# A change to a kernel

A Trainium2 kernel in Tile. Each change is traced through the code before it is run; then its result is given, and at the end why.

## The inputs

From the reference program:

~~~python
D_MODEL = 1024
BATCH = 1
SEQ = 2048
DEPTH = 1
N_HEADS = 8
HEAD_DIM = 64
N_KV_HEADS = 2
GQA_GROUP = N_HEADS // N_KV_HEADS
ATTN_WIDTH = N_HEADS * HEAD_DIM
WINDOW = 128
BLOCK = 128
CONV_WIDTH = D_MODEL - ATTN_WIDTH
CONV_GROUPS = 8
CONV_K = 3
MIX_WIDTH = ATTN_WIDTH + CONV_WIDTH
KV_WIDTH = N_KV_HEADS * HEAD_DIM
IN_COLS = ATTN_WIDTH + 2 * KV_WIDTH + 3 * CONV_WIDTH
D_FF = 4 * D_MODEL
EPS = 1e-6
NEG_INF = -1e30
kernel_name = "hymba_swa_sink_shortconv_relu2"
_drawn_inputs = setup_inputs
def setup_inputs(seed: int = 0) -> dict:
    key = jax.random.key(seed)
    ks = jax.random.split(key, 14)
    f32 = jnp.float32
    def nrm(k, shape, scale):
        return jax.random.normal(k, shape, f32) * scale
    return {
        "x": nrm(ks[0], (BATCH, SEQ, D_MODEL), 1.0),
        "attn_norm_g": 1.0 + nrm(ks[1], (DEPTH, D_MODEL), 0.02),
        "w_in": nrm(ks[2], (DEPTH, D_MODEL, IN_COLS), D_MODEL ** -0.5),
        "q_norm_g": 1.0 + nrm(ks[3], (DEPTH, HEAD_DIM), 0.02),
        "k_norm_g": 1.0 + nrm(ks[4], (DEPTH, HEAD_DIM), 0.02),
        "sinks": nrm(ks[5], (DEPTH, N_HEADS), 0.5),
        "conv_w": nrm(ks[6], (DEPTH, CONV_K, CONV_WIDTH), CONV_K ** -0.5),
        "attn_out_g": 1.0 + nrm(ks[7], (DEPTH, ATTN_WIDTH), 0.02),
        "conv_out_g": 1.0 + nrm(ks[8], (DEPTH, CONV_WIDTH), 0.02),
        "w_out": nrm(ks[9], (DEPTH, MIX_WIDTH, D_MODEL), MIX_WIDTH ** -0.5),
        "mlp_norm_g": 1.0 + nrm(ks[10], (DEPTH, D_MODEL), 0.02),
        "w_up": nrm(ks[11], (DEPTH, D_MODEL, D_FF), D_MODEL ** -0.5),
        "w_down": nrm(ks[12], (DEPTH, D_FF, D_MODEL), D_FF ** -0.5),
    }
def setup_inputs(seed=0):
    import zlib
    import numpy as np
    out = dict(_drawn_inputs(seed))
    spreads = {}
    factors = {'q_norm_g': 4.636,
     'k_norm_g': 5.784,
     'sinks': 64.0,
     'attn_out_g': 75.3,
     'conv_out_g': 77.999,
     'mlp_norm_g': 14.421}
    for name, (base, spread) in spreads.items():
        noise = np.random.default_rng([zlib.crc32(name.encode()), seed]).standard_normal(out[name].shape)
        drawn = base * np.exp(spread * noise) if base else spread * noise
        out[name] = __import__('jax').numpy.asarray(drawn.astype(out[name].dtype))
    for name, factor in factors.items():
        out[name] = (out[name] * factor).astype(out[name].dtype)
    return out
~~~

## The kernel

This version passes the check below. Parts that the changes do not touch are left out, as marked.

~~~python
# ... lines 1 to 4 stand in the diff
from concourse._compat import with_exitstack
F32 = mybir.dt.float32
F32R = mybir.dt.float32r
BF16 = mybir.dt.bfloat16
I32 = mybir.dt.int32
U16 = mybir.dt.uint16
AF = mybir.ActivationFunctionType
ALU = mybir.AluOpType
AX = mybir.AxisListType
ET = mybir.EngineType
P = 128
D = 1024
S = 2048
KD = D // P
HEADS, KVH, DH = 8, 2, 64
GQ = HEADS // KVH
AW = HEADS * DH
CW = D - AW
NCT = CW // P
DFF = 4 * D
# ... lines 25 to 31 left out
CH = 512
NT = CH // P
NCHUNK = S // CH
NAT, NWOP, NW = 5, 4, 4
ORDER = (1, 2, 6, 5, 3, 7, 4)
ORDER_DOWN = (5, 3, 1, 2, 6, 7, 4)
GOES_ON = (2, 3, 4)
AFTER = {1: 2, 5: 3, 7: 4}
BW = 512
NB = BW // P
BLK = NB * BW
NCG = DFF // (2 * P)
NTB = S // (2 * BW)
FIRST = (1, 6, 2)
START = 4
BUNDLE, PRE, PRE_X = 3, 8, 12
LEAD, LEAD_DOWN = 3, 2
NOP = 10
EARLY = 4
# ... lines 51 to 56 stand in the diff
X_EVERY = 2
# ... lines 58 to 82 stand in the diff
    tc: tile.TileContext,
    x: bass.AP,
    attn_norm_g: bass.AP,
    w_in: bass.AP,
    q_norm_g: bass.AP,
    k_norm_g: bass.AP,
    sinks: bass.AP,
    conv_w: bass.AP,
    attn_out_g: bass.AP,
    conv_out_g: bass.AP,
# ... lines 93 to 97 left out
):
    nc = tc.nc
    xf = x[0]
# ... lines 101 to 104 left out
    both_pool = ctx.enter_context(tc.tile_pool(name="both", bufs=1, reuse_waits="tile"))
    wop_ctx = ExitStack()
    wop_pool = wop_ctx.enter_context(tc.tile_pool(name="wops", bufs=1, reuse_waits="tile"))
    mixers_ctx = ExitStack()
# ... lines 109 to 112 left out
    x1_dram = dram.tile([S, D], F32, name="x1_dram")
# ... lines 114 to 116 left out
    fop_dram = [
        [[dram.tile([P, 2, BW], F32, name=f"fop{tb}_{i}_{g}") for g in range(NCG // 2)] for i in range(len(ORDER))]
        for tb in range(NTB)
    ]
    rs_dram = [dram.tile([CH], F32, name=f"rs_dram{c}") for c in range(NCHUNK)]
    wds_dram = [[dram.tile([P, 2, BW], F32, name=f"wds{g}_{i}") for i in range(2)] for g in range(NCG // 2)]
    def bank(tag, name):
        return psum.tile([P, 512], F32, tag=tag, name=name, bufs=BANKS[tag])
    def row(tag, name, bufs, dt=F32):
        return pool.tile([P, D], dt, tag=tag, name=name, bufs=bufs)
# ... lines 127 to 146 left out
    def rsqrt(dst, ms):
        nc.gpsimd.tensor_scalar(ms, ms, EPS, None, op0=ALU.add)
        nc.gpsimd.tensor_tensor(dst, ms, mhalf[:, : ms.shape[1]], op=ALU.pow)
    stage = [0]
    def ahead(i):
        offset = PRIO[stage[0]][i]
        return tc.high_priority(offset=offset) if offset else nullcontext()
    parts_dram = {}
    n_pieces = [2]
    def raw_part(name):
        return pool.tile([P, 2048], F32, tag="raw", name=name, bufs=2)
    def high_low(c, name):
# ... lines 159 to 162 left out
        if name[2:4] == "wo" and c + 1 == NCHUNK:
            in_raw = name[5] == "1"
        if c and in_raw:
            return [pool.tile([P, 2048], F32R, tag="raw", name=f"{name}_{i}", bufs=2) for i in range(2)]
# ... lines 167 to 173 left out
    def load_raw(src_list, name):
        raw = raw_part(f"raw_{name}")
        for dst, src in src_list(raw):
            nc.sync.dma_start(dst, src)
        return raw
    def weights(src_list, c, name, gains=(None,) * 4):
        if c:
            hl = high_low(c, f"w_{name}{c}")
            with tc.high_priority(offset=100) if name == "wo11" and c + 1 == NCHUNK else nullcontext():
# ... lines 183 to 185 left out
        raw = raws.pop(name, None) or load_raw(src_list, name)
        hl = high_low(c, f"w_{name}")
        with ahead(7):
            for i, g in enumerate(gains):
                r = slice(i * 512, (i + 1) * 512)
                if g is None:
                    nc.scalar.copy(hl[0][:, r], raw[:, r])
                    nc.vector.tensor_tensor(hl[1][:, r], raw[:, r], hl[0][:, r].bitcast(F32), op=ALU.subtract)
                else:
                    nc.scalar.activation(hl[0][:, r], raw[:, r], AF.Copy, scale=g)
                    nc.vector.scalar_tensor_tensor(
                        hl[1][:, r], raw[:, r], g, hl[0][:, r].bitcast(F32), op0=ALU.mult, op1=ALU.subtract
                    )
        keep(hl, name)
        return hl
    def cols256(w, c0, pieces=1):
        def src(raw):
            r3 = raw.rearrange("p (k c) -> p k c", k=KD)
            w3 = w[:, c0 : c0 + 256].rearrange("(k p) c -> p k c", p=P)
            n = KD // pieces
# ... lines 206 to 211 stand in the diff
        last_sum[0] = nc.tensor.matmul(ps, st(1), mv(0), start=False, stop=last).ins
    def norm_stats(xt, name, rs=None, junk=None):
        if junk is None:
            junk = pool.tile([P, CHP], F32, tag="s2", name=f"junk_{name}", bufs=4)
        junk = junk.bitcast(BF16)[:, :D]
        ss = small.tile([P, 1], F32, tag="ss", name=f"ss_{name}", bufs=2)
        nc.scalar.activation(junk, xt, AF.Square, scale=D**-0.5, accum_out=ss)
        if rs is None:
            rs = small.tile([P, 1], F32, tag="rs", name=f"rs_{name}", bufs=2)
        rsqrt(rs, ss)
        return rs
    def scaled(xt, rs, gb):
        nc.vector.scalar_tensor_tensor(xt, xt, rs, gb, op0=ALU.mult, op1=ALU.mult)
    def norm(xt, gb, name):
        scaled(xt, norm_stats(xt, name), gb)
    def raised(xt, dst, name, tag="tr"):
        for k in range(2):
            pt = bank(tag, f"pt_{name}_{k}")
            for j in range(NB):
                r = slice(j * P, (j + 1) * P)
                nc.tensor.transpose(pt[:, r], xt[:, k, r], ident)
            nc.scalar.copy(dst(k), pt)
            yield
    def load_turned(xb, src, r0, jj):
        for pg in range(4):
            rows = src[r0 : r0 + BW].rearrange("(q i) (k c) -> i k q c", i=TS, k=2)
# ... lines 238 to 241 left out
    def turned(xb, k, dst, g, rs_row):
        nc.vector.transpose(dst, xb[:, k * BW : (k + 1) * BW])
        d3, r3 = dst.rearrange("p (t q) -> p t q", t=NT), rs_row.rearrange("p (q t) -> p t q", t=NT)
        nc.vector.scalar_tensor_tensor(d3, d3, g, r3, op0=ALU.mult, op1=ALU.mult)
    def x_put(tb, t, i, b):
        dst = xop_dram[tb][ORDER.index(i)]
        if tb:
            nc.sync.dma_start(dst[:, t * BW : (t + 1) * BW], b)
        else:
            nc.sync.dma_start(
                dst.rearrange("p (h t c) -> p h t c", h=2, t=NB)[:, :, t], b.rearrange("p (h c) -> p h c", h=2)
# ... lines 253 to 257 left out
    def x_blocks():
        for t in range(NT):
            tags = (("xt", 2), ("xt", 2), ("gb", 1), *((("x1", NT),) * 4), ("xt", 2))[2 * t : 2 * t + 2]
            rows = [row(tag, f"xt_m{c}_{t}", bufs) for c, (tag, bufs) in enumerate(tags)]
            for c, xt in enumerate(rows):
                r = (c * NT + t) * P
                nc.sync.dma_start(xt, x1_dram[r : r + P, :])
            for _ in range(X_WAIT):
                yield
            for c, xt in enumerate(rows):
                r = c * NT + t
                with ahead(12):
                    nc.scalar.activation(xt, xt, AF.Copy, scale=rs_x1[:, r : r + 1])
                for k in range(2):
                    with ahead(12), tc.issue_after(last_sum[0]):
                        pt = bank("tr", f"pt_m{c}_{t}_{k}").rearrange("p (j q) -> p j q", j=NB)
                        b = xt[:, k * BW : (k + 1) * BW]
                        for j in range(NB):
                            nc.tensor.transpose(pt[:, j], b[:, j * P : (j + 1) * P], ident)
                        nc.vector.tensor_tensor(
# ... lines 278 to 280 left out
                            op=ALU.mult,
                        )
                    yield
            b11, b21, b12, b22 = (xt[:, k * BW : (k + 1) * BW] for xt in rows for k in range(2))
            for i, b in ((3, b22), (1, b11), (2, b21)):
                x_put(0, t, i, b)
            yield
            for i, dst, a, b in ((5, b11, b12, b11), (7, b12, b22, b12), (6, b22, b22, b11), (4, b21, b21, b22)):
                with ahead(13):
                    nc.vector.tensor_tensor(dst, a, b, op=ALU.subtract)
                    x_put(0, t, i, dst)
                yield
    def gain_row(g, name):
        gb = row("gb", name, 1)
        nc.sync.dma_start(gb, g[0].partition_broadcast(P))
        return gb
# ... lines 297 to 339 stand in the diff
    def pieces(blk):
        return blk.rearrange("p (k c) -> p k c", k=NB)
    def load_op(src, name, raw=None, early=False):
        place, tag, bufs = (both_pool, "w", NW) if early else (ops, "op", NOP)
        op = place.tile([P, 2, 2, BW], F32R, tag=tag, name=f"op_{name}", bufs=bufs)
        if raw is None:
            raw = op[:, 1].bitcast(F32)
            nc.sync.dma_start(flat(raw), flat(src))
        nc.scalar.copy(op[:, 0], raw)
        nc.vector.tensor_tensor(op[:, 1], raw, op[:, 0].bitcast(F32), op=ALU.subtract)
        return op
    def load_x(tb, p):
        src = xop_dram[tb][ORDER.index(p)].rearrange("p (h k c) -> p h k c", h=2, k=2)
        ops_ = [load_op(src[:, h], f"x{tb}_{p}_{h}", early=p in ORDER[:2]) for h in range(2)]
# ... lines 354 to 356 left out
    def load_up(b, n, i, k):
        c0 = (2 * n + i - 1) * P
        nc.sync.dma_start(pieces(b), wu[(k - 1) * BW : k * BW, c0 : c0 + P].rearrange("(k p) c -> p k c", p=P))
    def split_up(blk, name):
        op = wop_pool.tile([P, 2, NB, P], F32R, tag="wop", name=f"wop_{name}", bufs=NWOP)
        hi, lo = (op[:, i].rearrange("p k c -> p (k c)") for i in range(2))
        splits.append(nc.scalar.copy(hi, blk).ins)
        lows.append(nc.vector.tensor_tensor(lo, blk, hi.bitcast(F32), op=ALU.subtract).ins)
# ... lines 365 to 368 left out
    def begin_mlp():
        xops[0, 1] = load_x(0, 1)
        for i, (m, p) in enumerate(early_ups):
            b = pool.tile([P, CHP], F32, tag="s2", name=f"wu_first{i}", bufs=4)[:, :BW]
# ... lines 373 to 375 left out
    raw0 = [raw_part(f"raw_q{half}") for half in range(2)]
    hl0 = [wop_pool.tile([P, 2, AW], F32R, tag="wop", name=f"w_q0_{k}", bufs=NWOP) for k in range(NWOP)]
    hl0 += [row("x1", f"w_q0_{k}", NT, F32R).rearrange("p (i c) -> p i c", i=2) for k in range(NWOP, KD)]
    h = parts(pool, "h", "a0")
    rs0_both = small.tile([P, 2, NT], F32, name="rs0")
    rs0, rs0_2 = rs0_both[:, 0], rs0_both[:, 1]
    g_rows = pool.tile([P, CHP], F32, tag="s2", name="g_rows", bufs=4)[:KD, :P]
    g_in_all = const.tile([P, KD], F32, name="g_in")
    g_in = [g_in_all[:, k : k + 1] for k in range(KD)]
    KH = KD // 2
    by_k = lambda w: w.rearrange("p (k c) -> p k c", k=KH)
# ... lines 387 to 389 left out
    g_cols = const.tile([P, KD], F32, name="g_cols")
# ... lines 391 to 406 left out
    def keep_q(half):
        d = dram.tile([2, P, 2048], F32, name=f"q{half}")
        parts_dram[f"q{half}"] = [d[i] for i in range(2)]
        for k in range(KH):
            nc.sync.dma_start(
                d[:, :, k * AW : (k + 1) * AW].rearrange("i p c -> p i c"), hl0[half * KH + k].bitcast(F32)
            )
    def first_chunk(first):
        x0 = first.tile([P, NT, D], F32, name="x0")
        def load_x0(k, n):
            r = slice(k * P, (k + n) * P)
            nc.sync.dma_start(x0[:, :, r], xf[:CH, r].rearrange("(t p) c -> p t c", p=P))
        def load_w0(k, n):
            nc.sync.dma_start(
                by_k(raw0[k // KH])[:, k % KH : k % KH + n],
                wi[k * P : (k + n) * P, :AW].rearrange("(k p) c -> p k c", p=P),
            )
        def split0(k):
            raw = by_k(raw0[k // KH])[:, k % KH]
            nc.scalar.copy(hl0[k][:, 0], raw)
            nc.vector.tensor_tensor(hl0[k][:, 1], raw, hl0[k][:, 0].bitcast(F32), op=ALU.subtract)
# ... lines 428 to 431 left out
        def moved(k):
# ... lines 433 to 435 left out
            else:
                nc.vector.tensor_scalar(h[0][:, k], pt, g_in[k], None, op0=ALU.mult)
            nc.vector.scalar_tensor_tensor(
                h[1][:, k], pt, g_in[k], h[0][:, k].bitcast(F32), op0=ALU.mult, op1=ALU.subtract
            )
        def product0(k, order):
            for i, t in order:
                a, b = ((0, 0), (0, 1), (1, 0))[i]
                nc.tensor.matmul(
# ... lines 445 to 448 left out
                    stop=k + i == KD + 1,
# ... lines 450 to 457 left out
        for k in range(2, KD, 2):
# ... lines 459 to 466 left out
        pg = bank("tr", "pg")[:, :KD]
        nc.tensor.transpose(pg, g_rows, ident[:KD, :KD])
# ... lines 469 to 471 left out
        pzs = [bank(tag, f"pz0_0_{t}") for t, tag in enumerate(("mm", "mm", "mm", "tr"))]
        for k in range(KD):
# ... lines 474 to 476 left out
            else:
                nc.scalar.copy(hl0[0][:, 0], by_k(raw0[0])[:, 0])
                moved(0)
                nc.vector.tensor_tensor(hl0[0][:, 1], by_k(raw0[0])[:, 0], hl0[0][:, 0].bitcast(F32), op=ALU.subtract)
            if k == KH - 1:
                raw = load_raw(cols256(wi, AW), "qkv2")
            if k == KD - 1:
                raws["wc0"] = load_raw(cols256(wi, O_C), "wc0")
                load_gains(1)
            if k >= KH:
                norm_stats(x0[:, k - KH], f"a0_{k - KH}", rs0[:, k - KH : k - KH + 1])
            if k + 1 < KD:
# ... lines 489 to 494 left out
            if k + 2 < KD:
                turn(k + 2)
        rs0_in = nc.gpsimd.tensor_tensor(rs0_2, rs0, rs0, op=ALU.mult).ins
        hl = high_low(0, "w_qkv2")
        for i in range(4):
            r = slice(i * 512, (i + 1) * 512)
            nc.scalar.copy(hl[0][:, r], raw[:, r])
            nc.vector.tensor_tensor(hl[1][:, r], raw[:, r], hl[0][:, r].bitcast(F32), op=ALU.subtract)
        keep(hl, "qkv2")
        keep_q(0)
        w4 = [w.rearrange("p (k c) -> p k c", k=KD) for w in hl]
        for t in range(NT):
            nc.scalar.activation(z0[t][:, :AW], pzs[t], AF.Copy, scale=rs0[:, t : t + 1])
        for t in range(NT):
            ps = bank("at", f"pz0_1_{t}")[:, :256]
            hk = lambda s, k, t=t: h[s][:, k, t * P : (t + 1) * P]
            for k in range(KD):
                mm3(ps, lambda s, k=k: hk(s, k), lambda s, k=k: w4[s][:, k, :], k == 0, k == KD - 1)
            z_in.append(nc.scalar.activation(z0[t][:, AW:], ps, AF.Copy, scale=rs0[:, t : t + 1]).ins)
# ... lines 514 to 518 left out
    with tc.tile_pool(name="mix_small", bufs=1) as mix_small, tc.tile_pool(name="mix", bufs=1) as mix:
# ... lines 520 to 524 left out
        def project_qkv(c, h, z):
            z += [zrow(f"z{c}_{t}") for t in range(NT)]
            both = [[by_k(w) for w in weights(None, c, f"q{half}")] for half in range(2)]
            w4 = [w.rearrange("p (k c) -> p k c", k=KD) for w in weights(None, c, "qkv2")]
            for pc, t in ((0, 0), (0, 1), (1, 0), (0, 2), (0, 3), (1, 1), (1, 2), (1, 3)):
# ... lines 530 to 532 left out
                wk = (lambda s, k: w4[s][:, k, :]) if pc else (lambda s, k: both[k // (KD // 2)][s][:, k % (KD // 2), :])
                for k in range(KD):
                    mm3(ps, lambda s, k=k: hk(s, k), lambda s, k=k: wk(s, k), k == 0, k == KD - 1)
                    if (k % 2 or not pc) and k < KD - 1:
                        yield
                nc.scalar.copy(z[t][:, pc * AW : pc * AW + n], ps)
                if pc and not t:
                    qk_norm(c * NT, z[0])
                yield
        for i in range(2):
            nc.gpsimd.memset(row("xt", f"xt_first{i}", 2)[:, :1], 0.0)
        nh = HEADS + KVH
        mix_small.tile([P, 8], F32, name="mix_pad")
        def qk_norm(b, zt):
# ... lines 547 to 551 left out
            nc.vector.tensor_reduce(ssq, sq, axis=AX.X, op=ALU.add)
            rq = mix_small.tile([P, nh], F32, tag="rq", name=f"rq_{nm}", bufs=2)
            rsqrt(rq, ssq)
            nc.vector.tensor_tensor(zqk, zqk, rq[:, :, None].to_broadcast([P, nh, DH]), op=ALU.mult)
            for i, (h0, h1) in enumerate(((0, HEADS), (HEADS, nh))):
                nc.vector.tensor_tensor(
                    zqk[:, h0:h1], zqk[:, h0:h1], g_qk[:, i, None, :].to_broadcast([P, h1 - h0, DH]), op=ALU.mult
                )
        def qk_transpose(b, zt):
            nm = f"b{b}"
            own = b % 2
            lo, hi = slice(0, DH), slice(DH, P)
# ... lines 564 to 570 left out
            for i, (a, o) in enumerate(((lo, hi), (hi, lo))):
                nc.scalar.copy(qt[a, :, i, :], p3[a])
                nc.vector.tensor_tensor(qt[o, :, i, :], p3[a], qt[a, :, i, :].bitcast(F32), op=ALU.subtract)
                nc.scalar.copy(kw[a, i, i, own, :], pk[a])
                nc.scalar.copy(kw[o, 1 - i, i, own, :], pk[a])
# ... lines 576 to 580 left out
        def softmax(b, qt):
# ... lines 582 to 585 left out
            for pr in range(HEADS // 2):
# ... lines 587 to 597 left out
                s2 = sc[:, pr * 2 : pr * 2 + 2, :]
                nc.scalar.copy(s2, ps[:, :, own, :])
                for j in range(2):
                    other = ps[:, j, 1 - own, :] if b else neg.to_broadcast([P, P])
                    nc.vector.copy_predicated(s2[:, j, :], later, other)
# ... lines 603 to 611 left out
            nc.vector.tensor_tensor(es, sink, ngm, op=ALU.add)
            nc.scalar.activation(es, es, AF.Exp)
            nc.vector.tensor_tensor(den, den, es, op=ALU.add)
            nc.vector.reciprocal(den, den)
            nc.vector.tensor_tensor(sc, sc, den[:, :, None].to_broadcast([P, HEADS, P]), op=ALU.mult)
            return sc
        def values(b, zt, v_before, sc, n_fill, fill):
            nm = f"b{b}"
            own = b % 2
            def probabilities(kv):
# ... lines 622 to 629 left out
                nc.scalar.copy(p0[:, 0, :], pt)
# ... lines 631 to 645 left out
            def split_values(v, dst, kv):
                vh = dst[:, :, kv, :]
                nc.scalar.copy(vh, v[:, None, :].to_broadcast([P, 2, DH]))
                nc.vector.tensor_tensor(dst[:, 0, 1 - kv, :], v, vh[:, 0, :].bitcast(F32), op=ALU.subtract)
            with ahead(4):
                if b:
                    nc.gpsimd.tensor_tensor(v_diff, zt[:, O_V:O_B], v_before, op=ALU.subtract)
                for kv in range(KVH):
                    zv = zt[:, O_V + kv * DH : O_V + (kv + 1) * DH]
                    split_values(zv, vz[:, own, kv], kv)
                    if b:
                        with tc.issue_after(z_in[-1]) if b < NT else nullcontext():
# ... lines 658 to 663 left out
            for kv in range(KVH):
                with ahead(5):
                    ps = bank("at", f"po_{nm}_{kv}")
                    po.append(ps)
                    n_mm = 2 * len(pps[kv])
                    for i, (part, vs, pp) in enumerate([(pa, vs, p) for vs, p in pps[kv] for pa in range(2)]):
# ... lines 670 to 673 left out
            with ahead(6):
                o = pool.tile([P, CHP], F32, tag="s2", name=f"o_{nm}", bufs=4)[:, :CH]
                for kv in range(KVH):
                    a, z_ = (slice(kv * DH, (kv + 1) * DH), slice((1 - kv) * DH, (2 - kv) * DH))
                    nc.scalar.copy(o[a], po[kv][z_])
                    nc.vector.tensor_tensor(o[a], po[kv][a], o[a], op=ALU.add)
                at = pool.tile([P, 2, NCT, P], F32R, tag="at", name=f"at_{nm}", bufs=NAT)
                ah, al = (at[:, i].rearrange("p i q -> p (i q)") for i in range(2))
                nc.scalar.copy(ah, o)
                nc.vector.tensor_tensor(al, o, ah.bitcast(F32), op=ALU.subtract)
                nc.scalar.activation(o, o, AF.Square)
                nc.vector.tensor_tensor(o[:, : 2 * P], o[:, : 2 * P], o[:, 2 * P :], op=ALU.add)
                nc.vector.tensor_tensor(o[:, :P], o[:, :P], o[:, P : 2 * P], op=ALU.add)
            return at, o
# ... lines 688 to 693 stand in the diff
        def conv_pair(c, h, j, yt, ssc):
            nm = f"c{c}_{j}"
            def group(hl, ps, i):
                w4 = [w.rearrange("p (k c) -> p k c", k=KD) for w in hl]
                for k in range(KD):
                    mm3(
                        ps,
                        lambda s, k=k: w4[s][:, k, i * P : (i + 1) * P],
                        lambda s, k=k: h[s][:, k, :],
                        k == 0,
                        k == KD - 1,
                    )
                    if k < KD - 1:
                        yield
            hl = weights(cols256(wi, O_C + j * 256), c, f"wc{j}")
            gc = []
            for i in range(2):
                ps = bank("mm", f"pc_{nm}_{i}")
                yield from group(hl, ps, i)
                g = pool.tile([P, CHP], F32, tag="s2", name=f"u_{nm}_{i}", bufs=4)
                if c:
                    nc.scalar.copy(g[:, 2 : CH + 2], ps)
                else:
                    nc.vector.tensor_tensor(g[:, 2 : CH + 2], ps, rs0_row, op=ALU.mult)
                gc.append(g)
                yield
            hl = weights(cols256(wi, O_X + j * 256), c, f"wx{j}")
            conv = []
            for i in range(2):
                ct = 2 * j + i
                ps = bank("mm", f"px_{nm}_{i}")
                yield from group(hl, ps, i)
# ... lines 726 to 732 stand in the diff
                    for tap in (1, 2):
                        nc.vector.scalar_tensor_tensor(
                            y, u[:, tap : tap + CH], cw[:, ct, tap : tap + 1], y, op0=ALU.mult, op1=ALU.add
                        )
                conv.append(y)
                yield
            hl = weights(cols256(wi, O_B + j * 256), c, f"wb{j}")
            if not c and not j:
                keep_q(1)
            for i in range(2):
                ct = 2 * j + i
                ps = bank("mm", f"pb_{nm}_{i}")
                yield from group(hl, ps, i)
                y = conv[i]
                with ahead(10):
# ... lines 748 to 754 stand in the diff
                    else:
                        nc.scalar.activation(y, y, AF.Square)
                        nc.vector.tensor_tensor(ssc, ssc, y, op=ALU.add)
                yield
        ahead_parts = {}
        def out_weights(c, half, dh):
            cs = slice(dh * 512, (dh + 1) * 512)
            def src(raw):
                r3 = raw.rearrange("p (i c) -> p i c", i=NCT)
                if half:
# ... lines 765 to 772 left out
            gains = [g_y[:, half, i : i + 1] for i in range(NCT)]
            return weights(src, c, f"wo{half}{dh}", gains=gains)
        def out_projection(c, half, ys, rs, x1):
            for dh in range(2):
                cs = slice(dh * 512, (dh + 1) * 512)
                hi_first = dh and not half and c + 1 == NCHUNK
                hl = ahead_parts.pop((half, dh), None) or out_weights(c, half, dh)
                if half and dh and c + 1 == NCHUNK:
# ... lines 781 to 783 left out
                if half and not dh:
                    order = sorted(order, key=lambda x: (x[0] == NT - 1, x[1] == NCT - 1))
                pss = {}
                for t, i in order:
                    if not i:
                        pss[t] = bank("mm", f"pout{c}_{half}_{dh}_{t}")
                    ps = pss[t]
                    def y(s, i=i, t=t):
                        return ys[i][:, s, t * P : (t + 1) * P] if half else ys[t][:, s, i, :]
                    if hi_first and t == 0:
                        sums = [(a, 0, k) for k in range(NCT) for a in range(2)] + [(0, 1, k) for k in range(NCT)]
                        for n in range(3 * i, 3 * i + 3):
                            a, s, k = sums[n]
                            nc.tensor.matmul(
                                ps, ys[t][:, a, k, :], w4[s][:, k, :], start=n == 0, stop=n + 1 == len(sums)
                            )
                    else:
                        mm3(ps, y, lambda s, i=i: w4[s][:, i, :], i == 0, i == NCT - 1)
# ... lines 802 to 807 stand in the diff
                        )
                        if dh and not half:
                            r = (c * NT + t) * P
                            eng = nc.gpsimd if c + 1 == NCHUNK else nc.sync
                            eng.dma_start(x1_dram[r : r + P, :], x1[t])
                            if c + 1 < NCHUNK:
                                norm_stats(x1[t], f"m{c}_{t}", rs_x1[:, c * NT + t : c * NT + t + 1])
                                if t + 1 == NT and c == NCHUNK - 2:
                                    rs_out(c)
                    yield
        def besides(c, before, h, yt, rc, x1, h_next, z_next):
# ... lines 819 to 828 stand in the diff
            for t in range(NT):
                r = (c * NT + t) * P
                xr = row("x1", f"x1_{c}_{t}", NT)
# ... lines 832 to 848 stand in the diff
                                pc[:, t : t + 1], ssc[:, t * P : (t + 1) * P], mean, start=True, stop=True
                            )
                        ms = mix_small.tile([P, NT], F32, tag="msc", name=f"ms_c{c}", bufs=1)
                        with tc.high_priority(offset=SOON):
                            if c:
                                if c + 1 == NCHUNK:
                                    nc.scalar.copy(ms, pc[:, :NT])
                                else:
                                    nc.vector.tensor_copy(ms, pc[:, :NT])
                                rsqrt(rc, ms)
                            else:
                                nc.vector.tensor_tensor(ms, pc[:, :NT], rs0_2, op=ALU.mult)
                                rsqrt(rc, ms)
                                nc.gpsimd.tensor_tensor(rc, rc, rs0, op=ALU.mult)
            yield from out
            if c + 1 < NCHUNK:
                yield from project_qkv(c + 1, h_next, z_next)
            else:
                begin_mlp()
        def mixers(c, before, h, z):
            last = c + 1 == NCHUNK
            n_fill = FILL[c]
            stage[0] = c
            at, yt, x1, h_next, z_next = [], [], [], [], []
            ra = small.tile([P, NT], F32, tag="ra", name=f"ra{c}", bufs=2)
            rc = small.tile([P, NT], F32, tag="rc", name=f"rc{c}", bufs=2)
            steps = besides(c, before, h, yt, rc, x1, h_next, z_next)
            left = out_projection(c, 0, at, ra, x1)
            spare = (NT - 1) * NCT if last else 0
            def fill(n):
                nonlocal spare
                for _ in range(n):
                    if next(steps, steps) is steps and spare:
                        spare -= 1
                        next(left)
            def scores(t):
                with ahead(0):
                    qt = qk_transpose(c * NT + t, z[t])
                fill(n_fill[t + 1][0])
                with ahead(1):
                    sc = softmax(c * NT + t, qt)
                if t + 1 < NT:
                    with ahead(2):
# ... lines 892 to 898 left out
            for t in range(NT):
                b = c * NT + t
                if t + 1 < NT:
                    sc.append(scores(t + 1))
                fill(n_fill[t + 1][1])
                for late in range(2):
                    if t and late == ((c, t) in LATE_RSTD):
                        with ahead(3):
# ... lines 907 to 910 left out
                at.append(a)
            for _ in steps:
                pass
            def rest():
                for i, _ in enumerate(left):
                    if i == REST:
                        attn_rstd(b, sqa, ra[:, NT - 1 : NT])
                    yield
            return rest(), h_next, z_next
        z = z0
        rs0_at = pool.tile([P, 2, CH], F32, tag="at", name="rs0_row", bufs=NAT)
# ... lines 922 to 928 left out
        nc.scalar.copy(rs0_row, pr)
        with tc.issue_after(rs0_in):
            nc.gpsimd.tensor_scalar(g_qk[:, 0, :], g_qk[:, 0, :], DH**-0.5, None, op0=ALU.mult)
        nsink = const.tile([P, HEADS], F32, name="nsink")
        with tc.issue_after(rs0_in):
            nc.gpsimd.tensor_scalar(nsink, sink, -1.0, None, op0=ALU.mult)
# ... lines 935 to 939 left out
        g_row = [gain_row(attn_norm_g, "g_attn")]
        left = iter(())
        for c in range(NCHUNK):
            left, h, z = mixers(c, left, h, z)
        for _ in left:
            pass
    mixers_ctx.close()
    stage[0] = NCHUNK
    up_ctx = ExitStack()
    ops = ctx.enter_context(tc.tile_pool(name="mlp_ops", bufs=1, side="right", reuse_waits="tile"))
    pool = up_ctx.enter_context(tc.tile_pool(name="mlp_up", bufs=1, reuse_waits="tile"))
    def tt(dst, a, b, op=ALU.subtract):
        nc.gpsimd.tensor_tensor(dst, a, b, op=op)
    def piece(tag, name):
        return pool.tile([P, BW], F32, tag=tag, name=name, bufs=UP_BUFS[tag])
    for tag in ("u2", "f11", "f12", "s1", "s2", "s4", "u4", "st"):
        nc.gpsimd.memset(piece(tag, f"{tag}_first")[:, :1], 0.0)
    nc.gpsimd.memset(pool.tile([P, D], F32, tag="xt", name="xt_m_first", bufs=2)[:, :1], 0.0)
    nc.gpsimd.memset(piece("w", "w_first")[:, :1], 0.0)
    class Weights:
# ... lines 960 to 968 left out
        def piece(self, p, i, k):
            if p not in self.w:
                self.w[p] = self.raw(self.n, i, k)
        def raw(self, n, i, k):
# ... lines 973 to 975 left out
        def sums(self):
# ... lines 977 to 979 left out
            nc.vector.tensor_tensor(w[5], w[7], w[4], op=ALU.add)
# ... lines 981 to 987 left out
    def up_out(n, p, ps, v):
# ... lines 989 to 993 left out
        def tt(dst, a, b, op=ALU.subtract):
            nc.vector.tensor_tensor(dst, a, b, op=op)
        def add(dst, b):
            return nc.vector.tensor_tensor(dst, ps, b, op=ALU.add).ins
# ... lines 998 to 1002 left out
        if p == 1:
            v["u2"] = piece("st" if third else "u2", f"u2_{nm}")
            with tc.issue_after(splits[-1]) if tb == 0 and 2 <= n < START else nullcontext():
                nc.scalar.copy(v["u2"], ps)
# ... lines 1007 to 1011 left out
        elif p == 6:
            add(v["u2"], v["u2"])
        elif p == 5:
            v["u4"] = piece("st" if third else "u4", f"u4_{nm}")
            sums.append(add(v["u4"], v["u2"]))
        elif p == 7:
            add(v["u4"], v["u4"])
            relu2(v["u4"])
            put(4, v["u4"], nc.scalar)
        elif p == 3:
            v["12"] = piece("f12", f"f12_{nm}")
            add(v["12"], v["u2"])
            relu2(v["12"])
            s1 = piece("s1", f"s1_{nm}")
            tt(s1, v["12"], v["u4"], ALU.add)
            put(5, s1, nc.gpsimd)
            v["s2"] = piece("s2", f"s2_{nm}")
            tt(v["s2"], s1, v["11"])
            put(6, v["s2"], nc.gpsimd)
            tt(v["12"], v["11"], v["12"])
            put(7, v["12"], nc.gpsimd)
        else:
            add(v["u2"], v["u2"])
# ... lines 1035 to 1037 left out
            tt(s4, v["u2"], v["s2"])
            put(3, s4, nc.gpsimd)
    def prepare_rest():
        c = NCHUNK - 1
        for t in range(NT):
            nm = f"m{c}_{t}"
            r = c * CH + t * P
            xt = pool.tile([P, D], F32, tag="xt", name=f"xt_{nm}", bufs=2)
            nc.sync.dma_start(xt, x1_dram[r : r + P, :])
            norm_stats(xt, nm, rs_x1[:, r // P : r // P + 1], junk=piece("st", f"junk_{nm}"))
            yield
        rs_out(c)
        rows = pool.tile([P, 2, BW], F32, tag="xt", name="rs_rest", bufs=2)
        for i in range(2):
            nc.sync.dma_start(rows[:, i], rs_dram[2 + i].partition_broadcast(P))
        def fetch(jj, i):
            xb = pool.tile([P, D], F32, tag="xt", name=f"xt_r{i}_{jj}", bufs=2)
            load_turned(xb, x1_dram, (2 + i) * BW, jj)
            return xb
        xb = fetch(0, 0)
        yield
        for jj in range(NB):
            b = {}
            for i in range(2):
                for k in range(2):
                    b[k, i] = piece("st", f"st_m{2 + i}_{jj}_{k}")
                    turned(xb, k, b[k, i], g_cols[:, NB * k + jj : NB * k + jj + 1], rows[:, i])
                    yield
                    yield
                if not i:
                    xb = fetch(jj, 1)
                elif jj + 1 < NB:
                    xb = fetch(jj + 1, 0)
            yield
# ... lines 1072 to 1077 left out
            for _ in range(3):
                yield
            for i, dst, b0, b1 in ((5, b11, b12, b11), (7, b12, b22, b12), (6, b22, b22, b11), (4, b21, b21, b22)):
                tt(dst, b0, b1)
                put(i, dst)
                yield
    seq = []
    def follow(products, between):
        between = iter(between)
        for x in products:
            seq.append(x)
            seq.extend(y for y in (next(between, None),) if y)
# ... lines 1090 to 1108 left out
    assert len(seq) == len(set(seq)) == 7 * NTB * NCG
    uses = {}
    for i, (n, p) in enumerate(seq):
        uses.setdefault((n // NCG, p), []).append(i)
    wts, ps, vs = {}, {}, {}
    others, begin = prepare_rest(), seq.index((BUNDLE - 1, 3))
    wanted = []
    for i, (n, p) in enumerate(seq):
# ... lines 1117 to 1147 left out
    steps = [(p, g) for p in ORDER_DOWN for g in range(NCG // 2)]
    dops, pool_tags = {}, set()
    def ready_down(i):
        if i >= len(steps):
            return
        p, g = steps[i]
        def raw(name):
            tag = "raw" if "raw" in pool_tags else "xt"
            return pool.tile([P, 2, BW], F32, tag=tag, name=f"raw{p}_{g}_{name}", bufs={"raw": 5, "xt": 2}[tag])
        def b(i, k):
            r = raw(f"{i}{k}")
            src = wd[4 * g * P : 4 * (g + 1) * P, (k - 1) * BW : k * BW]
            nc.sync.dma_start(r, src.rearrange("(k i p) c -> i p k c", i=2, p=P)[i - 1])
            return r
        def kept(i):
            r = raw(f"t{i}")
# ... lines 1164 to 1185 left out
        w = load_op(None, f"w{p}_{g}", raw=w, early=early(0))
        x = ORDER_DOWN.index(p)
        dops[i] = [w] + [load_op(fop_dram[tb][x][g], f"f{p}_{tb}_{g}", early=early(1 + tb)) for tb in range(NTB)]
    nc.gpsimd.memset(ops.tile([P, 2, 2, BW], F32R, tag="op", name="op_first", bufs=NOP)[:, 0, 0, :1].bitcast(F32), 0.0)
# ... lines 1190 to 1198 left out
    for i, (n, p) in enumerate(seq):
        tb = n // NCG
        for j in range(LEAD_DOWN):
            if i == len(seq) - NB + j * (NB - 1):
                with tc.issue_after(sums[-1] if j else lows[len(seq) // 2]):
# ... lines 1204 to 1211 left out
        for k in range(NB):
            for j, (a, b) in enumerate(((0, 0), (0, 1), (1, 0))):
# ... lines 1214 to 1222 left out
        if i >= begin:
            next(others, None)
    up_ctx.close()
    wop_ctx.close()
    pool_tags.add("raw")
    pool = ctx.enter_context(tc.tile_pool(name="mlp_down", bufs=1, reuse_waits="tile"))
    for tag in ("x1", "u"):
        nc.gpsimd.memset(pool.tile([P, NB, BW], F32, tag=tag, name=f"{tag}_first", bufs=DOWN_BUFS[tag])[:, 0, :1], 0.0)
    def banks(tb, name):
        tags = (("at",) * 4, ("mm", "mm", "mm", "tr"))[tb]
        return [bank(tag, f"{name}_{j}") for j, tag in enumerate(tags)]
    def block(tag, name):
        return pool.tile([P, NB, BW], F32, tag=tag, name=name, bufs=DOWN_BUFS[tag])
    def add(dst, ps, b):
        for j in range(NB):
            nc.vector.tensor_tensor(dst[:, j], ps[j], b[:, j], op=ALU.add)
    def down_out(tb, p, ps, v):
        def residual(i, k):
            b = block("x1", f"x1_{tb}_{i}{k}")
            r0 = (2 * tb + i - 1) * BW
# ... lines 1243 to 1247 left out
        def put(i, k, b, j):
            r0 = (2 * tb + i - 1) * BW + j * P
            eng = nc.sync if p == ORDER_DOWN[-1] else nc.gpsimd
            eng.dma_start(of[r0 : r0 + P, (k - 1) * BW : k * BW], b[:, j])
        def last(i, k, b):
# ... lines 1253 to 1256 left out
            if ends:
                r0 = (2 * tb + i - 1) * BW + j * P + P
# ... lines 1259 to 1293 left out
    ps, vs = {}, {tb: {} for tb in range(NTB)}
# ... lines 1295 to 1324 left out
def kernel(**inputs):
# ... lines 1326 to 1332 left out
    for name in _INS:
        a = _np.ascontiguousarray(inputs[name])
        arrays[f"in_{name}_dram"] = a
        args.append(nc.dram_tensor(f"in_{name}_dram", a.shape, _mybir.dt.from_np(a.dtype), kind="ExternalInput").ap())
    for i, (shape, dtype) in enumerate(_OUTS):
        dt = _mybir.dt.from_np(_np.dtype(dtype))
        args.append(nc.dram_tensor(f"out_{i}_dram", shape, dt, kind="ExternalOutput").ap())
# ... lines 1340 to 1344 left out
~~~

## The check

Each version is built for the chip and then run in the instruction-level simulator with its race detector on. The run must end, and the outputs must be finite and agree with the reference within bounds. A version can fail by a data race, a semaphore race, a deadlock, NaN or inf, wrong values, a read of memory that it has not written, or a refusal by the build. The simulator fills memory that was never written with NaN and refuses most reads of bytes that still belong to an earlier tile. Tile gives a tile its slot at its first write; tiles of one tag take their slots in the order in which the code first writes them, while other ready work may be reordered; a deadlock over slots is found when the kernel is built.

## Change 1, to the kernel above

~~~diff
--- before.py
+++ after.py
@@ -1,4 +1,4 @@
-from contextlib import ExitStack, nullcontext
+from contextlib import ExitStack, contextmanager, nullcontext
 import concourse.bass as bass
 import concourse.tile as tile
 from concourse import mybir
@@ -51,6 +51,7 @@
 DOWN_BUFS = {"u": 2, "x1": 7}
 UP_BUFS = {"w": 17, "u2": 3, "f11": 2, "u4": 2, "f12": 2, "s1": 1, "s2": 1, "s4": 1, "st": 5}
 PC = (2, 1)
+EARLIER = (16, 18, 23, 35, 38)
 CHP = CH + 32
 STEPS = 3
 X_WAIT = 3
@@ -58,25 +59,11 @@
 TS = 32
 REST = 7
 LATER = 190
-LATE_RSTD = (
-    (3, 3),
-    (2, 2),
-)
+LATE_RSTD = ((3, 3), (2, 2))
 SPIN = (5, 2)
 SOON = 330
-PRIO = (
-    (60, 0, 160, -10, 30, 0, 20, -10, -20, 30, 0, 300, 0, 0),
-    (220, -60, -60, -50, 40, 0, 20, 40, -60, 280, 0, 0, 0, 0),
-    (200, 0, 10, -60, 40, 0, 200, -40, 20, 280, 200, 0, 0, 0),
-    (200, 20, 180, 240, 0, 0, 40, 40, 240, 0, 0, 30, 0, 0),
-    (160, 80, 0, 10, 0, 0, 20, -20, -20, 0, 0, 120, 0, 0),
-)
-FILL = (
-    ((14, 15), (9, 9, 11, 8, 1), (9, 6, 8, 8, 2), (10, 11, 9, 8, 4), (13, 10, 7, 6, 1)),
-    ((25, 15), (9, 16, 11, 8, 1), (9, 8, 13, 3, 2), (13, 12, 15, 6, 5), (9, 14, 11, 5, 3)),
-    ((20, 17), (9, 16, 11, 9, 1), (9, 5, 11, 7, 2), (16, 8, 15, 6, 6), (9, 15, 10, 5, 2)),
-    ((27, 6), (9, 9, 5, 6, 3), (6, 7, 7, 5, 5), (8, 13, 8, 7, 8), (11, 3, 10, 3, 2)),
-)
+PRIO = ((60, 0, 160, -130, 30, 0, 20, -10, 0, 0, 0, 300, 0, 10), (160, -60, -120, -60, 40, 0, 20, 40, 0, -150, 0, 0, 0, -120), (80, 0, 10, 0, 40, 0, 200, -40, 0, -60, 320, 120, 0, 0), (230, 20, 180, 240, 0, 0, 40, 40, 0, 0, 0, 30, 0, 0), (160, 80, 0, 10, 0, 0, 20, -20, -20, 0, 0, 120, 0, 0))
+FILL = (((14, 15), (9, 9, 11, 8, 1), (9, 6, 8, 8, 2), (10, 11, 5, 8, 4), (11, 10, 9, 6, 0)), ((25, 15), (9, 16, 11, 8, 1), (9, 10, 11, 3, 2), (13, 12, 15, 6, 5), (9, 13, 11, 5, 2)), ((20, 17), (9, 16, 11, 10, 1), (9, 5, 11, 7, 2), (16, 7, 15, 2, 6), (9, 15, 10, 5, 1)), ((27, 6), (9, 9, 5, 6, 3), (7, 7, 7, 9, 5), (4, 11, 9, 7, 8), (11, 3, 9, 3, 3)))
 @with_exitstack
 def hymba_layer(
     ctx: ExitStack,
@@ -206,6 +193,12 @@
             return [(r3[:, i * n : (i + 1) * n], w3[:, i * n : (i + 1) * n]) for i in range(pieces)]
         return src
     last_sum = [None]
+    gates = {}
+    factors = set()
+    @contextmanager
+    def behind():
+        with tc.issue_after(gates["act"]), tc.issue_after(gates["dve"]):
+            yield
     def mm3(ps, st, mv, first, last):
         nc.tensor.matmul(ps, st(0), mv(0), start=first, stop=False)
         nc.tensor.matmul(ps, st(0), mv(1), start=False, stop=False)
@@ -297,43 +290,61 @@
     def parts(pool_, tag, name):
         return [pool_.tile([P, KD, CH], F32R, tag=f"{tag}{s}", name=f"{tag}{s}_{name}", bufs=1) for s in range(2)]
     def prepare(src, r0, gb, dst, name):
-        xs = []
+        xs, places, turned_ = {}, {}, {}
         def fetch(t):
-            xt = row("xt", f"xt_{name}_{t}", 2)
-            nc.sync.dma_start(xt, src[r0 + t * P : r0 + (t + 1) * P, :])
-            return xt
-        def halves(t, xt):
-            planes = [pool.tile([P, CHP], F32, tag="s2", name=f"half_{name}_{t}_{i}", bufs=4) for i in range(2)]
-            with ahead(8):
-                scaled(xt, norm_stats(xt, f"{name}_{t}", junk=planes[0]), gb)
+            xs[t] = row("xt", f"xt_{name}_{t}", 2)
+            nc.sync.dma_start(xs[t], src[r0 + t * P : r0 + (t + 1) * P, :])
+        def halves(t):
+            if t < 2:
+                place = row("x1", f"half_{name}_{t}", NT)
+                places[t] = [place[:, i * BW : (i + 1) * BW] for i in range(2)]
+            else:
+                places[t] = [
+                    pool.tile([P, CHP], F32, tag="s2", name=f"half_{name}_{t}_{i}", bufs=4)[:, :BW] for i in range(2)
+                ]
+            xt = xs[t]
+            with ahead(8), behind():
+                scaled(xt, norm_stats(xt, f"{name}_{t}", junk=places[t][0]), gb)
                 pairs = xt.bitcast(U16).rearrange("p (c i) -> p i c", i=2)
-                for i, plane in enumerate(planes):
-                    nc.scalar.copy(plane.bitcast(U16)[:, :D], pairs[:, i])
-                out = xt.bitcast(U16).rearrange("p (i k t) -> p i k t", i=2, k=KD)
-                for i, plane in enumerate(planes):
-                    nc.scalar.dma_start_transpose(out[:, i], plane.bitcast(U16)[:, :D])
-            return planes, out
-        def whole(t, planes, turned_):
-            with ahead(9):
-                for n, plane in enumerate(planes):
-                    ks = slice(n * KH, (n + 1) * KH)
-                    raw = plane[:, : KH * P]
+                for i, plane in enumerate(places[t]):
+                    nc.scalar.copy(plane.bitcast(U16), pairs[:, i])
+                turned_[t] = xt.bitcast(U16).rearrange("p (i k t) -> p i k t", i=2, k=KD)
+                if t < 2:
+                    out = xt.bitcast(U16).rearrange("p (k t) -> p k t", t=P)
+                    nc.scalar.dma_start_transpose(out, place.bitcast(U16))
+                else:
+                    for i, plane in enumerate(places[t]):
+                        nc.scalar.dma_start_transpose(turned_[t][:, i], plane.bitcast(U16))
+        def whole(t):
+            with ahead(9), behind():
+                for n, raw in enumerate(places[t]):
                     pairs = raw.bitcast(U16).rearrange("p (k t i) -> p i k t", k=KH, i=2)
                     for i in range(2):
-                        nc.vector.tensor_copy(pairs[:, i], turned_[:, i, ks])
+                        nc.vector.tensor_copy(pairs[:, i], turned_[t][:, i, n * KH : (n + 1) * KH])
+        def split(t):
+            with ahead(9), behind():
+                for n, raw in enumerate(places[t]):
                     raw = raw.rearrange("p (k t) -> p k t", k=KH)
-                    dh, dl = (d[:, ks, t * P : (t + 1) * P] for d in dst)
+                    dh, dl = (d[:, n * KH : (n + 1) * KH, t * P : (t + 1) * P] for d in dst)
                     nc.scalar.copy(dh, raw)
                     nc.vector.tensor_tensor(dl, raw, dh.bitcast(F32), op=ALU.subtract)
-        xs = [fetch(t) for t in range(2)]
+        fetch(0)
+        fetch(1)
         yield
+        for t in range(2):
+            halves(t)
+            yield
+        for t in range(2):
+            whole(t)
+            fetch(t + 2)
+            yield
+        dst += parts(pool, "h", name)
         for t in range(NT):
-            planes, turned_ = halves(t, xs[t])
-            yield
-            yield
-            whole(t, planes, turned_)
-            if t + 2 < NT:
-                xs.append(fetch(t + 2))
+            split(t)
+            if t < 2:
+                halves(t + 2)
+            if 0 < t < NT - 1:
+                whole(t + 1)
             yield
     def flat(blk):
         return blk.rearrange("p k c -> p (k c)")
@@ -688,6 +699,7 @@
         def attn_rstd(b, sqa, dst):
             pa = bank("tr", f"pa_b{b}")
             nc.tensor.matmul(pa[:, :1], sqa[:, :P], mean, start=True, stop=True)
+            factors.add((b // NT, 0, b % NT))
             ms = small.tile([P, 1], F32, tag="ms", name=f"ms_b{b}", bufs=2)
             nc.vector.tensor_copy(ms, pa[:, :1])
             rsqrt(dst, ms)
@@ -726,7 +738,7 @@
                 u = gc[i]
                 with ahead(10):
                     nc.gpsimd.tensor_copy(u[:, :2], halo[:, ct, :])
-                    nc.vector.tensor_tensor(u[:, 2 : CH + 2], ps, u[:, 2 : CH + 2], op=ALU.mult)
+                    gates["dve"] = nc.vector.tensor_tensor(u[:, 2 : CH + 2], ps, u[:, 2 : CH + 2], op=ALU.mult).ins
                     nc.gpsimd.tensor_copy(halo[:, ct, :], u[:, CH : CH + 2])
                     y = pool.tile([P, CHP], F32, tag="s2", name=f"y_{nm}_{i}", bufs=4)[:, :CH]
                     nc.vector.tensor_scalar(y, u[:, :CH], cw[:, ct, 0:1], None, op0=ALU.mult)
@@ -748,7 +760,7 @@
                     nc.vector.tensor_tensor(y, ps, y, op=ALU.mult)
                     yh = wop_pool.tile([P, 2, CH], F32R, tag="wop", name=f"yt_{nm}_{i}", bufs=NWOP)
                     yt.append(yh)
-                    nc.scalar.copy(yh[:, 0], y)
+                    gates["act"] = nc.scalar.copy(yh[:, 0], y).ins
                     nc.vector.tensor_tensor(yh[:, 1], y, yh[:, 0].bitcast(F32), op=ALU.subtract)
                     if ct == 0:
                         nc.scalar.activation(ssc, y, AF.Square)
@@ -802,6 +814,7 @@
                     if i < NCT - 1:
                         yield
                         continue
+                    assert (c, half, t) in factors
                     with ahead(11):
                         nc.vector.scalar_tensor_tensor(
                             x1[t][:, cs], ps, rs[:, t : t + 1], x1[t][:, cs], op0=ALU.mult, op1=ALU.add
@@ -819,10 +832,16 @@
             yield from before
             ssc = mix.tile([P, CH], F32, tag="ssc", name=f"ssc{c}", bufs=1)
             blocks = x_blocks() if c + 1 == NCHUNK else None
+            if c + 1 < NCHUNK:
+                steps = prepare(xf, (c + 1) * CH, g_row[0], h_next, f"a{c + 1}")
+            else:
+                steps = range(PC[0] + 1)
             for j in range(2):
                 for n, _ in enumerate(conv_pair(c, h, j, yt, ssc)):
                     if blocks and n % X_EVERY == 0:
                         next(blocks, None)
+                    if j and not blocks and n in EARLIER:
+                        next(steps)
                     yield
             for _ in blocks or ():
                 pass
@@ -832,17 +851,14 @@
                 nc.sync.dma_start(xr, xf[r : r + P, :])
                 x1.append(xr)
             out = out_projection(c, 1, yt, rc, x1)
-            if c + 1 < NCHUNK:
-                h_next += parts(pool, "h", f"h{c + 1}")
-                steps = prepare(xf, (c + 1) * CH, g_row[0], h_next, f"a{c + 1}")
-            else:
-                steps = range(PC[0] + 1)
             for i, _ in enumerate(steps):
-                yield
+                if c + 1 == NCHUNK:
+                    yield
                 for j in range(STEPS):
                     next(out, None)
                     yield
                     if (i, j) == PC:
+                        factors.update((c, 1, t) for t in range(NT))
                         pc = bank("tr", f"pc{c}")
                         for t in range(NT):
                             nc.tensor.matmul(
~~~

### Trace

1. Hunks in order.
   - The `contextmanager` import, `EARLIER`, and new `PRIO` and `FILL` numbers.
   - `gates`, `factors` and `behind()`, which adds NoSync edges.
   - `prepare` rewritten: tags "xt", "x1", "s2", "h0", "h1"; U16 views; DMA transposes on the scalar queue; `parts` moved inside it.
   - `factors.add` in `attn_rstd`, `.ins` captures on one DVE and one ACT instruction of `conv_pair`, and an assert in `out_projection`.
   - `besides`: `prepare` is created before the conv pairs, five steps run inside pair j=1, and the extra yield stays only for the last chunk.

2. Table shapes. Each new `PRIO` row counts 14 entries, and indices up to 13 are used. Every `FILL` entry keeps one pair and four 5-tuples. Negative offsets existed before.

3. Generator trips. `conv_pair` yields 3 x 2 x 8 = 48 times, so n = 16, 18, 23, 35, 38 all occur. They run: fetch 0 and 1; halves(0); halves(1); whole(0) with fetch(2); whole(1) with fetch(3). Four yields remain, t = 0..3. For c = 3, `blocks` is a generator, hence truthy, so `next(steps)` is never called on a `range`. The list change `dst += parts(...)` is in place, so `h_next` holds both tiles by the first trip of the later loop, before `project_qkv(c + 1, h_next, z_next)`.

4. Is each half whole before its split? Trip t=0: split(0), halves(2). t=1: split(1), halves(3), whole(2). t=2: split(2), whole(3). t=3: split(3). whole(0) and whole(1) came at n=35 and 38. Every `split` follows its `whole` in trace order, and the read-after-write goes through `places[t]`, which Tile tracks.

5. Transpose layout for t < 2. `place` is [128, 1024] F32, so 2048 U16; plane 0 is U16 0..1023 and plane 1 is 1024..2047. The input makes 16 blocks of 128, and `out` is xt as (k t) with k=16. Block i*8+k lands where `turned_[t]`, viewed "(i k t)" with k=8, reads [i, k]. The bytes match what the per-plane form used for t >= 2 produces. Dtype is 2 bytes, partitions 128, destination SBUF, and the queue is ACT, which the Trainium skill's DMA page allows. All these transposes share one issuing stream. Source and destination are different tiles.

6. `whole` sizes: raw is 512 F32 = 1024 U16 = 4 x 128 x 2, against `turned_[t][:, i, 4n:4n+4]`, 4 x 128. The junk for `norm_stats` is a 512-float slice bitcast to 1024 BF16, exactly D. The later copies rewrite all of it. `whole` overwrites the place after the transpose has read it, a tracked write-after-read.

7. "xt" has two slots. fetch(2) is traced after whole(0), the last reader of xt_0, and fetch(3) after whole(1). `split` reads `places` and the `dh` it has just written, not `xt`. No reader survives its slot.

8. "x1" has four slots. At c=0 they hold `w_q0_4..7`; are these still wanted at halves(0)? `keep_q(1)` is traced in pair j=0 and halves(0) in pair j=1, so their last readers precede. At c >= 1 the previous rows are read in `yield from before`, which ends before the conv pairs. half_0 and half_1 take two slots, x1_c_0 and x1_c_1 the other two.

9. Can x1_c_2 block for ever? Its load is traced before split(0), which releases half_0. split(0) needs whole(0), the gates, and the "h" slots. The h_c readers are all conv groups or earlier, already traced. None of them needs x1_c_2. Its first consumer is the out-projection epilogue for t=2, item 12, which split(0) does not await. The scheduler can therefore run split(0) and split(1) and free both slots; no cycle forms.

10. "s2" has four slots. half_2 and half_3 need four, with at most one `o_b` between them. If `half_3_1` finds none free, split(2) frees half_2 and depends on whole(2), the gates and the "h" slots, not on half_3. `attn_rstd` frees `o_b` independently. The conv tiles' last readers are traced before halves(2). halves(0) and halves(1) run while u and y fill "s2", but they use "x1" instead.

11. Gates. At n=18 both keys exist from pair 0. The gate instructions are the `u` multiply and the `yh` copy, both older in trace order; neither reads anything `prepare` writes. The `yh` copy needs a "wop" slot, freed by the previous chunk's half-1 projection, already traced. The edges point backwards only. `behind` closes before each yield, so nothing outside is caught.

12. Assert for half 1. Eight `next(out)` calls precede the PC point (i=2, j=1: 2*3+2). The sort key puts nine items with i < 3 and t < 3 first, so the first epilogue is item 10. The base order is in lines left out, but this sort groups it the same way. `factors.update` comes in time. With four remaining trips i=2 is reached; for c=3 `range(3)` also reaches it. `ssc` is complete, since both pairs ended.

13. Assert for half 0 at c=3. Yields of `besides`: 32 + 96 + 12 + 23 = 163. `FILL[3]` sums 33+32+35+39+29 = 168, so if every entry is spent, five items of `left` are taken early. `rest` calls `attn_rstd` after its eighth item, the 13th overall; the t=3 epilogue is item 16. Item 4 needs t=0, calculated long before. The old table also sums to 168, so this count is unchanged.

14. Other chunks. c=0 gives 96+12+20+48 = 176 yields against 174 fills; c=1 gives 208 against 211; c=2 gives 208 against 203. A surplus hits `spare` = 0 and does nothing; a shortfall is drained by `for _ in steps`. In each, `rest` computes the t=3 factor after item 8, ahead of item 16.

15. Space: "x1" rows stay [P, D], "s2" stays [P, CHP], no tag gains a slot. No PSUM bank is added.

16. Weighing. No certain fault was met. The riskiest new access is half_0 and half_1 in "x1", next to rows loaded before the splits; it closes because `split(t)` depends on no later "x1" tile and `keep_q(1)` precedes. What stays open is the builder's handling of one 16-block transpose and of two nested `issue_after` blocks, on which the Trainium skill does not say anything adverse. The forecast is a pass.

Verdict before the run: it passes the check (chance of passing: 86 in 100).

### Result

The version passed the check. It also gave the right result on a Trainium2 chip.

## Why change 1 passed

A near version read memory that it had not written, or went out of bounds:

~~~text
RuntimeError: Attempt to read data for sbuf tensor ra3_5233 (id: 472) accessed memory that's potentially conflicting with
  - ra1_2139 (line 878, id: 194)
~~~

From that version to this one (the hunks that bear on the fault; 7 others are left out):

~~~diff
--- before.py
+++ after.py
@@ -63,6 +63,6 @@
 SPIN = (5, 2)
 SOON = 330
-PRIO = ((60, 0, 160, -10, 30, -120, 10, -10, 0, 0, 0, 300, 0, 0), (220, -60, 0, -50, 40, 0, 20, 40, 0, 0, 0, 0, 0, 0), (200, 0, 10, -60, 40, 0, 200, -40, 0, 0, 200, 0, 0, 0), (200, 20, 180, 240, 0, 0, 40, 40, 0, 0, 0, 30, 0, 0), (160, 80, 0, 10, 0, 0, 20, -20, -20, 0, 0, 120, 0, 0))
-FILL = (((14, 15), (9, 9, 11, 8, 1), (9, 4, 8, 8, 2), (10, 11, 9, 8, 4), (13, 10, 7, 6, 1)), ((25, 15), (9, 16, 11, 7, 1), (9, 8, 13, 3, 3), (13, 12, 15, 6, 5), (9, 14, 11, 5, 4)), ((20, 17), (13, 16, 11, 9, 1), (9, 5, 11, 7, 2), (16, 8, 15, 6, 6), (9, 15, 10, 5, 2)), ((27, 6), (9, 9, 5, 6, 3), (6, 7, 7, 5, 5), (8, 13, 8, 7, 8), (11, 2, 10, 3, 3)))
+PRIO = ((60, 0, 160, -130, 30, 0, 20, -10, 0, 0, 0, 300, 0, 10), (160, -60, -120, -60, 40, 0, 20, 40, 0, -150, 0, 0, 0, -120), (80, 0, 10, 0, 40, 0, 200, -40, 0, -60, 320, 120, 0, 0), (230, 20, 180, 240, 0, 0, 40, 40, 0, 0, 0, 30, 0, 0), (160, 80, 0, 10, 0, 0, 20, -20, -20, 0, 0, 120, 0, 0))
+FILL = (((14, 15), (9, 9, 11, 8, 1), (9, 6, 8, 8, 2), (10, 11, 5, 8, 4), (11, 10, 9, 6, 0)), ((25, 15), (9, 16, 11, 8, 1), (9, 10, 11, 3, 2), (13, 12, 15, 6, 5), (9, 13, 11, 5, 2)), ((20, 17), (9, 16, 11, 10, 1), (9, 5, 11, 7, 2), (16, 7, 15, 2, 6), (9, 15, 10, 5, 1)), ((27, 6), (9, 9, 5, 6, 3), (7, 7, 7, 9, 5), (4, 11, 9, 7, 8), (11, 3, 9, 3, 3)))
 @with_exitstack
 def hymba_layer(
@@ -194,4 +194,10 @@
         return src
     last_sum = [None]
+    gates = {}
+    factors = set()
+    @contextmanager
+    def behind():
+        with tc.issue_after(gates["act"]), tc.issue_after(gates["dve"]):
+            yield
     def mm3(ps, st, mv, first, last):
         nc.tensor.matmul(ps, st(0), mv(0), start=first, stop=False)
@@ -694,4 +700,5 @@
             pa = bank("tr", f"pa_b{b}")
             nc.tensor.matmul(pa[:, :1], sqa[:, :P], mean, start=True, stop=True)
+            factors.add((b // NT, 0, b % NT))
             ms = small.tile([P, 1], F32, tag="ms", name=f"ms_b{b}", bufs=2)
             nc.vector.tensor_copy(ms, pa[:, :1])
@@ -808,4 +815,5 @@
                         yield
                         continue
+                    assert (c, half, t) in factors
                     with ahead(11):
                         nc.vector.scalar_tensor_tensor(
@@ -845,8 +853,11 @@
             out = out_projection(c, 1, yt, rc, x1)
             for i, _ in enumerate(steps):
+                if c + 1 == NCHUNK:
+                    yield
                 for j in range(STEPS):
                     next(out, None)
                     yield
                     if (i, j) == PC:
+                        factors.update((c, 1, t) for t in range(NT))
                         pc = bank("tr", f"pc{c}")
                         for t in range(NT):
~~~

The delicate place is `ra` in the last chunk. `rest()` writes column 3 with `attn_rstd(b, sqa, ra[:, NT - 1 : NT])` only after its own eighth item (`REST = 7`, counted from 0). `fill` may already have taken items of `left`. Column 3 is read in the epilogue of half 0's item 16, if the left-out base order takes `t` in turn.

In this version `besides` yields 32 + 96 + 12 + 23 = 163 times at c = 3. `FILL[3]` sums to 168, so five items go early and the write is traced after item 13. The line that keeps this is `if c + 1 == NCHUNK:` with its `yield`.

The near version lacked that yield: 32 + 96 + 9 + 23 = 160, and its `FILL[3]` also sums to 168. Eight items went early, `rest()`'s eighth was item 16, and the epilogue read column 3 before any write was traced. `ra` has `bufs=2`, so `ra3` takes `ra1`'s slot, which is the pair in the message; the column is likely, since the message does not name it. Tile orders accesses as traced, so no wait could repair it.

`assert (c, half, t) in factors` now stops such a count during the build. The rule comes from the code and the message.

The trace in hindsight. Step 13 decided it: 163 yields, five early items, the write after the 13th item and the read at the 16th. Step 16 still named "x1" as the riskiest access, not `ra`.

Step 14 is false in "208 against 203": `FILL[2]` sums 37 + 47 + 34 + 46 + 40 = 204. The four missing steps are drained all the same.

Step 11, "freed by the previous chunk's half-1 projection", fails at c = 0: there the "wop" slots first hold `w_q0_0` to `w_q0_3`, read by chunk 0's products and `keep_q(0)`.

Steps 12 and 13 rest partly on the left-out base order, and step 13 on unseen `fill` calls. The result settles both doubts of step 16: the 16-block transpose and the nested `issue_after`.

To carry over. When a change adds or removes a `yield` in a generator driven by fixed fill counts, recount total yields against total fills, and check that each value written at a fixed step is still traced before its first reader.
